# Weight feed in the feed-forward layers: paired weight splits, extra hi/lo slots placed in spare SBUF, and one fewer pair buffer in `ffn`

A Trainium2 kernel in Tile, reviewed for correctness before it was run.

## The reference

~~~python
import math
import jax, jax.numpy as jnp
from jax import lax
import numpy as np
D_MODEL = 2048
BATCH = 1
SEQ = 256
DEPTH = 2
N_A_LAYERS = DEPTH // 2
N_B_LAYERS = DEPTH - N_A_LAYERS
MEM_LEN = 256
MEM_HEADS = 4
MEM_HEAD_DIM = 128
MEM_WIDTH = MEM_HEADS * MEM_HEAD_DIM
MIX_WIDTH = D_MODEL
POOL_WIDTH = MIX_WIDTH - MEM_WIDTH
POOL_WINDOWS = (2, 4, 8, 16)
N_POOL_GROUPS = len(POOL_WINDOWS)
POOL_GROUP = POOL_WIDTH // N_POOL_GROUPS
DIFF_HEAD_DIM = 64
DIFF_V_DIM = 2 * DIFF_HEAD_DIM
DIFF_HEADS = POOL_WIDTH // DIFF_V_DIM
DIFF_QK_WIDTH = DIFF_HEADS * DIFF_HEAD_DIM
DIFF_V_WIDTH = DIFF_HEADS * DIFF_V_DIM
KV_WIDTH = 2 * DIFF_QK_WIDTH + DIFF_V_WIDTH
ROPE_THETA = 500000.0
ROPE_DIM = DIFF_HEAD_DIM // 4
D_FF = 4 * D_MODEL
Q_BLOCK = 128
EPS = 1e-6
NEG_INF = -1e30
kernel_name = 'yoco_pool_diffattn_memory_hybrid'
def rms_norm(x, g):
    xf = x.astype(jnp.float32)
    y = xf * lax.rsqrt(jnp.mean(xf * xf, axis=-1, keepdims=True) + EPS)
    return (y * g.astype(jnp.float32)).astype(x.dtype)
def rope_tables(seq):
    pos = jnp.arange(seq, dtype=jnp.float32)
    inv = ROPE_THETA ** (-(jnp.arange(ROPE_DIM // 2, dtype=jnp.float32) * 2.0) / ROPE_DIM)
    ang = pos[:, None] * inv[None, :]
    return jnp.cos(ang), jnp.sin(ang)
def partial_rope(t, cos, sin):
    half = ROPE_DIM // 2
    c = cos[None, :, None, :].astype(t.dtype)
    s = sin[None, :, None, :].astype(t.dtype)
    r1, r2, rest = t[..., :half], t[..., half:ROPE_DIM], t[..., ROPE_DIM:]
    return jnp.concatenate([r1 * c - r2 * s, r1 * s + r2 * c, rest], axis=-1)
def causal_multiscale_pool(u):
    B, S, _ = u.shape
    groups = u.astype(jnp.float32).reshape(B, S, N_POOL_GROUPS, POOL_GROUP)
    csum = jnp.cumsum(groups, axis=1)
    t = jnp.arange(S)
    outs = []
    for g, w in enumerate(POOL_WINDOWS):
        cg = csum[:, :, g]
        lag = jnp.pad(cg, ((0, 0), (w, 0), (0, 0)))[:, :S]
        count = jnp.minimum(t + 1, w).astype(jnp.float32)[None, :, None]
        outs.append((cg - lag) / count)
    mean = jnp.stack(outs, axis=2)
    return (mean - groups).astype(u.dtype)
def memory_cross_attention(q, mem, mem_norm_g, w_mem_kv, mq_g, mk_g):
    B, S, _ = q.shape
    M = mem.shape[1]
    mkv = rms_norm(mem, mem_norm_g) @ w_mem_kv
    k = mkv[..., :MEM_WIDTH].reshape(B, M, MEM_HEADS, MEM_HEAD_DIM)
    v = mkv[..., MEM_WIDTH:].reshape(B, M, MEM_HEADS, MEM_HEAD_DIM)
    q = rms_norm(q.reshape(B, S, MEM_HEADS, MEM_HEAD_DIM), mq_g)
    k = rms_norm(k, mk_g)
    s = jnp.einsum('bqhd,bkhd->bhqk', q, k).astype(jnp.float32) * (MEM_HEAD_DIM ** -0.5)
    p = jax.nn.softmax(s, axis=-1).astype(v.dtype)
    o = jnp.einsum('bhqk,bkhd->bqhd', p, v)
    return o.reshape(B, S, MEM_WIDTH)
def differential_attention(q1, q2, k1, k2, v, lam):
    B, S, H, dk = q1.shape
    dv = v.shape[-1]
    nb = S // Q_BLOCK
    scale = dk ** -0.5
    key_pos = jnp.arange(S)
    def blockify(t):
        return t.reshape(B, nb, Q_BLOCK, H, dk).transpose(1, 0, 2, 3, 4)
    def one_block(args):
        q1b, q2b, start = args
        q_pos = start + jnp.arange(Q_BLOCK)
        mask = key_pos[None, :] <= q_pos[:, None]
        def probs(qb, k):
            s = jnp.einsum('bqhd,bkhd->bhqk', qb, k).astype(jnp.float32) * scale
            return jax.nn.softmax(jnp.where(mask, s, NEG_INF), axis=-1)
        a = probs(q1b, k1) - lam * probs(q2b, k2)
        return jnp.einsum('bhqk,bkhd->bqhd', a.astype(v.dtype), v)
    starts = jnp.arange(nb) * Q_BLOCK
    out = lax.map(one_block, (blockify(q1), blockify(q2), starts))
    return out.transpose(1, 0, 2, 3, 4).reshape(B, S, H, dv)
def shared_kv(x, kv_norm, w_kv, k_norm, cos, sin):
    B, S, _ = x.shape
    kv = rms_norm(x, kv_norm) @ w_kv
    k1 = kv[..., :DIFF_QK_WIDTH].reshape(B, S, DIFF_HEADS, DIFF_HEAD_DIM)
    k2 = kv[..., DIFF_QK_WIDTH:2 * DIFF_QK_WIDTH].reshape(B, S, DIFF_HEADS, DIFF_HEAD_DIM)
    v = kv[..., 2 * DIFF_QK_WIDTH:].reshape(B, S, DIFF_HEADS, DIFF_V_DIM)
    k1 = partial_rope(rms_norm(k1, k_norm), cos, sin)
    k2 = partial_rope(rms_norm(k2, k_norm), cos, sin)
    return k1, k2, v
def squared_relu_mlp(h, w1, w2):
    z = jax.nn.relu(h @ w1)
    return (z * z) @ w2
def setup_inputs(seed: int = 0) -> dict:
    key = jax.random.key(seed)
    ks = jax.random.split(key, 20)
    f32 = jnp.float32
    def nrm(k, shape, scale):
        return jax.random.normal(k, shape, f32) * scale
    def gain(k, shape, noise=0.02):
        return 1.0 + noise * jax.random.normal(k, shape, f32)
    return {
        'x': nrm(ks[0], (BATCH, SEQ, D_MODEL), 1.0),
        'mem': nrm(ks[1], (BATCH, MEM_LEN, D_MODEL), 1.0),
        'mix_norm': gain(ks[2], (DEPTH, D_MODEL)),
        'w_in': nrm(ks[3], (DEPTH, D_MODEL, MIX_WIDTH), D_MODEL ** -0.5),
        'w_out': nrm(ks[4], (DEPTH, MIX_WIDTH, D_MODEL), 0.5 * MIX_WIDTH ** -0.5),
        'mem_norm': gain(ks[5], (DEPTH, D_MODEL)),
        'w_mem_kv': nrm(ks[6], (DEPTH, D_MODEL, 2 * MEM_WIDTH), D_MODEL ** -0.5),
        'mem_q_norm': gain(ks[7], (DEPTH, MEM_HEAD_DIM)),
        'mem_k_norm': gain(ks[8], (DEPTH, MEM_HEAD_DIM)),
        'ffn_norm': gain(ks[9], (DEPTH, D_MODEL)),
        'w_ff1': nrm(ks[10], (DEPTH, D_MODEL, D_FF), D_MODEL ** -0.5),
        'w_ff2': nrm(ks[11], (DEPTH, D_FF, D_MODEL), 0.5 * D_FF ** -0.5),
        'pool_w': nrm(ks[12], (N_A_LAYERS, N_POOL_GROUPS, POOL_GROUP, POOL_GROUP), POOL_GROUP ** -0.5),
        'pool_scale': gain(ks[13], (N_A_LAYERS, POOL_WIDTH), 0.1),
        'kv_norm': gain(ks[14], (D_MODEL,)),
        'w_kv': nrm(ks[15], (D_MODEL, KV_WIDTH), D_MODEL ** -0.5),
        'k_norm': gain(ks[16], (DIFF_HEAD_DIM,)),
        'q_norm': gain(ks[17], (N_B_LAYERS, DIFF_HEAD_DIM)),
        'diff_lambda': nrm(ks[18], (N_B_LAYERS, 4, DIFF_HEAD_DIM), 0.1),
        'subln_norm': gain(ks[19], (N_B_LAYERS, DIFF_V_DIM)),
    }
def reference(x, mem, mix_norm, w_in, w_out, mem_norm, w_mem_kv, mem_q_norm, mem_k_norm,
              ffn_norm, w_ff1, w_ff2, pool_w, pool_scale, kv_norm, w_kv, k_norm, q_norm,
              diff_lambda, subln_norm):
    B, S, _ = x.shape
    cos, sin = rope_tables(S)
    sk1 = sk2 = sv = None
    for i in range(DEPTH):
        if i == N_A_LAYERS:
            sk1, sk2, sv = shared_kv(x, kv_norm, w_kv, k_norm, cos, sin)
        u = rms_norm(x, mix_norm[i]) @ w_in[i]
        if i < N_A_LAYERS:
            a = i
            pooled = causal_multiscale_pool(u[..., :POOL_WIDTH])
            token_out = jnp.einsum('bsgc,gcd->bsgd', pooled, pool_w[a]).reshape(B, S, POOL_WIDTH) * pool_scale[a]
            mem_q = u[..., POOL_WIDTH:]
        else:
            b = i - N_A_LAYERS
            lam_init = 0.8 - 0.6 * math.exp(-0.3 * i)
            q1 = u[..., :DIFF_QK_WIDTH].reshape(B, S, DIFF_HEADS, DIFF_HEAD_DIM)
            q2 = u[..., DIFF_QK_WIDTH:2 * DIFF_QK_WIDTH].reshape(B, S, DIFF_HEADS, DIFF_HEAD_DIM)
            q1 = partial_rope(rms_norm(q1, q_norm[b]), cos, sin)
            q2 = partial_rope(rms_norm(q2, q_norm[b]), cos, sin)
            lq = diff_lambda[b].astype(jnp.float32)
            lam = jnp.exp(jnp.sum(lq[0] * lq[1])) - jnp.exp(jnp.sum(lq[2] * lq[3])) + lam_init
            o = differential_attention(q1, q2, sk1, sk2, sv, lam)
            token_out = (rms_norm(o, subln_norm[b]) * (1.0 - lam_init)).reshape(B, S, DIFF_V_WIDTH)
            mem_q = u[..., 2 * DIFF_QK_WIDTH:]
        mem_out = memory_cross_attention(mem_q, mem, mem_norm[i], w_mem_kv[i], mem_q_norm[i], mem_k_norm[i])
        x = x + jnp.concatenate([token_out, mem_out], axis=-1) @ w_out[i]
        x = x + squared_relu_mlp(rms_norm(x, ffn_norm[i]), w_ff1[i], w_ff2[i])
    return x
_drawn_inputs = setup_inputs
def setup_inputs(seed=0):
    import zlib
    import numpy as np
    out = dict(_drawn_inputs(seed))
    spreads = {}
    factors = {'mix_norm': 6.318,
     'mem_norm': 8.0,
     'mem_q_norm': 8.0,
     'mem_k_norm': 8.0,
     'ffn_norm': 3.539,
     'kv_norm': 8.0,
     'k_norm': 8.0,
     'q_norm': 8.0,
     'subln_norm': 8.0}
    for name, (base, spread) in spreads.items():
        noise = np.random.default_rng([zlib.crc32(name.encode()), seed]).standard_normal(out[name].shape)
        drawn = base * np.exp(spread * noise) if base else spread * noise
        out[name] = __import__('jax').numpy.asarray(drawn.astype(out[name].dtype))
    for name, factor in factors.items():
        out[name] = (out[name] * factor).astype(out[name].dtype)
    return out
~~~

## The kernel before

This version passed the check below.

Parts that the change does not touch are left out, as marked.

~~~python
import math
from contextlib import ExitStack
import numpy as np
import concourse.bass as bass
import concourse.tile as tile
from concourse import mybir
from concourse._compat import with_exitstack
F32 = mybir.dt.float32
F32R = mybir.dt.float32r
AF = mybir.ActivationFunctionType
ALU = mybir.AluOpType
AX = mybir.AxisListType
PSUM = bass.MemoryType.PSUM
P = 128
T = 256
NK = 16
HEADS = 12
EPS = 1e-6
LAM_INIT = 0.8 - 0.6 * math.exp(-0.3)
NH = 725
NBLK = 5796
SLOTS, AHEAD, LOADS, RAWS = 6, 3, 3, 4
PER_PART = 60
CN = 0.5 ** (1.0 / 3.0)
LNC = math.log(CN)
G_MIX, G_MEM, G_FFN, G_KV = 0, 32, 64, 96
G_PS, G_MQ, G_MK, G_QN, G_KN, G_SUB = 112, 124, 126, 128, 129, 130
G_QR, G_KR = 131, 163
NPAR = 195
C_ID, C_MASK, C_COS, C_SIN, C_INV = 0, 128, 256, 288, 320
NCST = 336
NLAM = 256
WIN = (2, 4, 8, 16)
# ... lines 34 to 40 left out
class Plan:
    def __init__(self):
        self.entries = []
        self.npos = 0
        self.jobs = []
        self.slabs = []
    def close(self):
        prep = []
        for job in self.jobs:
            prep.append(job)
            if job[0] == "S" and job[2] == 1:
                prep.append(("K", job[1]))
        self.prep = prep
        self.where = {job: i for i, job in enumerate(prep)}
        self.loads = []
        self.need = {}
        for p in prep:
            if p[0] == "S" and p[2] == 0:
                self.loads += [("S", p[1], 0), ("S", p[1], 1)]
            elif p[0] == "N" and p[1] % 2 == 0:
                self.loads.append(("N", p[1] // 2))
            self.need[p] = len(self.loads) - 1
        rows = sorted(self.loads, key=lambda r: r[0] == "N" and 8 * r[1] + 8 > self.npos)
        self.row = {r: h for h, r in enumerate(rows)}
        of = {}
        pos = 0
        for what in self.entries:
            of.setdefault(pos // 8, []).append(what)
            pos += what[4]
        self.order = []
        for r in rows:
            self.order += of[r[1]] if r[0] == "N" else self.slabs[r[1]][r[2]]
class Feed:
    def __init__(self, tc, wst, wpool, rows, plan, dry):
        self.tc, self.nc, self.wst, self.wpool, self.rows = tc, tc.nc, wst, wpool, rows
        self.plan, self.dry = plan, dry
        self.pos = 0
        self.slab_no = 0
        self.lp = self.pp = 0
        self.raw = {}
        self.split = {}
        self.t1 = None
        self.loads_ahead = LOADS
        self.t1_of = [None] * 3
        self.behind = None
        self.cast_behind = []
        self.gate = None
        if not dry:
            self.hi = wpool.tile([P, SLOTS * 512], F32R, name="hi_ring")
            self.lo = wpool.tile([P, SLOTS * 512], F32R, name="lo_ring")
            self.busy = [False] * SLOTS
            self.at = 0
    def load(self, upto):
        while self.lp < min(upto, len(self.plan.loads)):
            r = self.plan.loads[self.lp]
            h = self.plan.row[r]
            n = 1024
            if r[0] == "N":
                n = min(1024, (self.plan.npos - 8 * r[1]) * P)
                t = self.wpool.tile([P, 1024], F32, tag="raw", bufs=RAWS, name=f"raw{h}")
            elif r[2] and r[1] % 2:
                t = self.spare
            else:
                t = self.rows.tile([P, 1024], F32, tag="rows", bufs=3, name=f"slab{h}")
            if r[0] == "N":
                self.nc.sync.dma_start(t[:, 0:n], self.wst[h, :, 0:n])
            elif r[2] == 0:
                if r[1] % PER_PART == 0:
                    self.first_sum(r[1])
# ... lines 110 to 112 left out
            else:
                self.nc.sync.dma_start(t, self.wst[h])
                self.nc.gpsimd.dma_start(t[:, 0:512], self.wst[h, :, 512:1024], accum_op=ALU.add)
            self.raw[r] = t
            self.lp += 1
    def first_sum(self, n):
        i = n % len(self.t1)
        assert self.t1_of[i] is None
        self.t1_of[i] = n
        left, right = (self.wst[self.plan.row["S", n, c], :, 0:512] for c in range(2))
        self.nc.sync.dma_start(self.t1[i], left)
        self.nc.gpsimd.dma_start(self.t1[i], right, accum_op=ALU.add)
    def order(self, one, other):
        self.tc.add_manual_dep(
            one.ins, other,
            mybir.DependencyInfo(
                mybir.DependencyClass.NoSync, mybir.DependencyReason.SCHED_ONLY
            ),
        )
    def _slots(self, n):
        a = self.at if self.at + n <= SLOTS else 0
        if any(self.busy[a : a + n]):
            return None
        for i in range(a, a + n):
            self.busy[i] = True
        self.at = (a + n) % SLOTS
        return a
    def _split(self, job, src, n):
        a = self._slots(n)
        if a is None:
            return False
        hi, lo = self.hi[:, a * 512 : (a + n) * 512], self.lo[:, a * 512 : (a + n) * 512]
        self.last_cast = self.nc.scalar.copy(hi, src)
        if self.cast_behind:
            self.order(self.last_cast, self.cast_behind.pop())
        low = self.nc.vector.tensor_sub(lo, src, hi.bitcast(F32))
        if job[0] == "S":
            self.last_low = low
        if self.behind:
            self.order(low, self.behind)
            self.behind = None
        self.split[job] = (hi, lo, range(a, a + n))
        return True
    def _prepare(self, p):
        add = self.nc.vector.tensor_add
        self.load(self.plan.need[p] + 1 + self.loads_ahead)
        if p[0] == "N":
            r = ("N", p[1] // 2)
            c = p[1] % 2 * 512
            if not self._split(p, self.raw[r][:, c : c + 512], 1):
                return False
            if c:
                del self.raw[r]
            return True
        ra, rb = self.raw[("S", p[1], 0)], self.raw.get(("S", p[1], 1))
        t1 = self.t1[p[1] % len(self.t1)]
        if p[0] == "K":
            one = add(ra[:, 0:512], t1, rb[:, 512:1024])
            self.order(one, self.last_low.ins.name)
            add(ra[:, 512:1024], ra[:, 0:512], ra[:, 512:1024])
            if self.gate:
                self.order(one, self.gate)
                self.gate = None
            return True
        src, n = ((ra, 2), (t1, 1), (rb, 2), (ra, 2))[p[2]]
        if not self._split(p, src, n):
            return False
        if p[2] == 3:
            self.t1_of[p[1] % len(self.t1)] = None
            del self.raw[("S", p[1], 0)], self.raw[("S", p[1], 1)]
        return True
    def fill(self, job):
        i = self.plan.where[job]
        while self.pp < min(i + 1 + AHEAD, len(self.plan.prep)):
            if not self._prepare(self.plan.prep[self.pp]):
                assert self.pp > i
                break
            self.pp += 1
    def free(self, job):
        for i in self.split.pop(job)[2]:
            self.busy[i] = False
    def quad(self, what):
        job = ("N", self.pos // 4)
        if self.dry:
            self.plan.entries += what if isinstance(what, list) else [what]
            if self.pos % 4 == 0:
                self.plan.jobs.append(job)
            return Nothing(), Nothing()
        if self.pos % 4 == 0:
            self.fill(job)
        return self.split[job][:2]
    def block(self, what):
        hi, lo = self.quad(what)
        s = slice(self.pos % 4 * P, self.pos % 4 * P + P)
        return hi[:, s], lo[:, s]
    def used(self, n=1):
        self.pos += n
        if self.dry:
            self.plan.npos = self.pos
        elif self.pos % 4 == 0:
            self.free(("N", self.pos // 4 - 1))
    def slab(self, rows):
        if self.dry:
            self.plan.slabs.append(rows)
        self.slab_no += 1
        return self.slab_no - 1
    def job(self, n, j):
        job = ("S", n, j)
        if self.dry:
            self.plan.jobs.append(job)
            return Nothing(), Nothing()
        self.fill(job)
        return self.split[job][:2]
    def job_used(self, n, j):
        if not self.dry:
            self.free(("S", n, j))
@with_exitstack
def trunk(ctx: ExitStack, tc: tile.TileContext, *args):
    plan = Plan()
    none = Nothing()
    program(none, none, plan, True, *[none] * len(args))
    plan.close()
    program(ctx, tc, plan, False, *args)
    return plan.order
def program(ctx, tc, plan, dry, xT, memT, par, lam, cst, wst, yT):
    nc = tc.nc
    cp = ctx.enter_context(tc.tile_pool(name="cp", bufs=1))
    sp = ctx.enter_context(tc.tile_pool(name="sp", bufs=1))
    wp = ctx.enter_context(tc.tile_pool(name="wp", bufs=1))
    tp = ctx.enter_context(tc.tile_pool(name="tp", bufs=1))
    pp = ctx.enter_context(tc.tile_pool(name="pp", bufs=1, space=PSUM))
    nc.scalar.preload_act_table_set("natural_log_exp_and_others")
    feed = Feed(tc, wst, wp, tp, plan, dry)
    acc = {}
    pend = {}
    now = [0]
    def at(d, fn, rank=1):
        pend.setdefault(now[0] + d, []).append((rank, fn))
    def tick():
        now[0] += 1
        for _, fn in sorted(pend.pop(now[0], []), key=lambda x: x[0]):
            fn()
    def flush():
        while pend:
            tick()
    def vt(name):
        return tp.tile([P, T], F32, tag="v", bufs=6, name=name)
    def mmt(name):
        return pp.tile([P, 512], F32, tag="mm", bufs=3, name=name)
# ... lines 262 to 265 left out
    param = cp.tile([P, NPAR], F32, name="param")
    const = cp.tile([P, NCST], F32, name="const")
    memraw = sp.tile([P, NK, T], F32, tag="S1", name="memraw")
    resid = cp.tile([P, NK, T], F32, name="resid")
# ... lines 270 to 272 left out
    def load_x(k, n):
        nc.sync.dma_start(resid[:, k : k + n, :], xT[:, k : k + n, :])
    if not dry:
        feed.load(1)
    load_mem(0, 1)
    load_mem(1, 1)
    if not dry:
        feed.load(2)
    load_mem(2, 2)
    if not dry:
        feed.load(3)
    load_mem(4, 4)
    nc.sync.dma_start(param[:, 0:G_MEM], par[:, 0:G_MEM])
    nc.sync.dma_start(param[:, G_MEM + NK :], par[:, G_MEM + NK :])
    if not dry:
        feed.load(4)
    ident = const[:, C_ID : C_ID + P]
    ones_d = cp.tile([P, P], F32, name="ones_d")
    ones_h = cp.tile([P, 2], F32, name="ones_h")
    eps = cp.tile([P, 1], F32, name="eps")
    lnc = cp.tile([P, 1], F32, name="lnc")
# ... lines 294 to 297 left out
    warm = pp.tile([P, P], F32, tag="st", bufs=1, name="warm")
    ones_c = nc.const_aps.tensor(1.0, (P, P), F32)
    for _ in range(10):
        nc.tensor.matmul(warm, ones_c, ones_c, start=True, stop=True)
    def gcol(c):
        return param[:, c : c + 1]
    def rsqrt(out, mean):
# ... lines 305 to 311 left out
        stt(t2, mean, EPS, t, ALU.add, ALU.mult)
        stt(out, t2, 3.0 * CN * CN, h, ALU.subtract, ALU.mult, reverse0=True)
    def rsqrt_cols(out, v, parts=None):
        n = v.shape[-1]
        w = [tp.tile([P, 16], F32, tag="w8", bufs=8, name="rc")[:, :n] for _ in range(4)]
# ... lines 317 to 324 left out
        nc.vector.tensor_mul(w[3], w[2], v)
        stt(out, w[3], 3.0 * CN * CN, w[1], ALU.subtract, ALU.mult, reverse0=True)
    def stat(name):
        return pp.tile([P, T], F32, tag="st", bufs=1, name=name)
# ... lines 329 to 331 left out
    def split_plain(dst, src):
        nc.scalar.copy(dst[:, 0:T], src)
        nc.vector.tensor_sub(dst[:, T : 2 * T], src, dst[:, 0:T].bitcast(F32))
    def a_part(ps, w, l, n, ks, xs, first=True, last=True, between=None):
        ks = list(ks)
        i = 0
# ... lines 338 to 391 left out
    def rstd_from(name):
        st = stat("st_" + name)
        nc.tensor.matmul(st, ones_d, acc[name], start=True, stop=True)
        r = cp.tile([P, T], F32, tag="r_" + name, name="r_" + name)
        rsqrt(r, st)
        return r
    def columns(name, tag="st"):
        st = pp.tile([P, T], F32, tag=tag, bufs=1, name="tc_" + name)
# ... lines 400 to 404 left out
        v = tp.tile([P, 2], F32, tag="m2", bufs=12, name="cv")
        nc.vector.tensor_scalar_add(v, st[:, 0:4].rearrange("p (a b) -> p a b", b=2)[:, :, 0], EPS)
        col = cp.tile([P, 2], F32, tag="c_" + name, name="c_" + name)
        rsqrt_cols(col, v)
        col2 = cp.tile([P, 2], F32, tag="d_" + name, name="d_" + name)
        nc.vector.tensor_mul(col2, col, col)
        return col, col2
    def key_rows(ps, cols, d):
        n = 512 // d
        raw = tp.tile([P, 2, 512], F32, tag="rows", bufs=3, name="krow")
        v = tp.tile([P, 2, n], F32, tag="w16", bufs=6, name="kv")
        for t in range(2):
# ... lines 417 to 419 left out
            sq = tp.tile([P, 512], F32, tag="rowsq", bufs=1, name="ksq")
# ... lines 421 to 426 left out
        y = tp.tile([P, 2 * n], F32, tag="w16", bufs=6, name="ky")
# ... lines 428 to 433 left out
    def query_rows(ps, cols, d):
        raw = tp.tile([P, 2, 512], F32, tag="rows", bufs=3, name="qrow")
        n = 512 // d
        v = tp.tile([P, 2 * n], F32, tag="w16", bufs=6, name="qv")
        for t in range(2):
            nc.scalar.copy(by_head(raw[:, t, :], d), by_map(ps[t], d))
            sq = tp.tile([P, 512], F32, tag="rowsq", bufs=1, name="qsq")
# ... lines 441 to 450 left out
    def query_scale(v, cols):
        n = v.shape[-1] // 2
        y = tp.tile([P, 2 * n], F32, tag="y16", bufs=3, name="qy")
# ... lines 454 to 459 left out
    def rope(raw, tabs):
        for t in range(2):
            rows = raw[:, t, :].rearrange("p (h d) -> p h d", d=64)
            c, s = (x[:, 16 * t : 16 * t + 16].unsqueeze(1) for x in tabs)
            a = tp.tile([P, 8, 16], F32, tag="rope_a", bufs=2, name="ra")
            b = tp.tile([P, 8, 16], F32, tag="rope_b", bufs=2, name="rb")
# ... lines 466 to 473 left out
    def rope_tables(g, name):
        tabs = []
        for i, c in enumerate((C_COS, C_SIN)):
            t = cp.tile([P, 32], F32, name=f"{name}{i}")
# ... lines 478 to 484 left out
    def turn_rows(raw, i, dst, g, low=None):
        t4 = pp.tile([P, 2, T], F32, tag="ot"[i // 2 % 2], bufs=1, name="tr")
        for c in range(2):
            for t in range(2):
                nc.tensor.transpose(
                    t4[:, c, t * P : t * P + P], raw[:, t, (i + c) * P : (i + c) * P + P], ident
                )
        nc.scalar.activation(dst, t4, AF.Copy, scale=g)
        if low is not None:
            stt(low, t4, g, dst.bitcast(F32), ALU.mult, ALU.subtract)
    def split_rows(hi, lo, ps, cols):
        nc.scalar.activation(hi, ps, AF.Copy, scale=cols)
        stt(lo, ps, cols, hi.bitcast(F32), ALU.mult, ALU.subtract)
    def mem_query(src, gq, cols):
        q = vt("mq")
        sq = vt("mq_sq")
        ql = tp.tile([P, T], F32R, tag="acc", bufs=1, name="mq_lo")
# ... lines 502 to 505 left out
        y = tp.tile([P, 2], F32, tag="m2", bufs=12, name="mq_y")
        def stats():
            st = stat("st_mq")
            for t in range(2):
                nc.tensor.matmul(
                    st[:, 2 * t : 2 * t + 2], sq[:, t * P : t * P + P], ones_h,
                    start=True, stop=True,
                )
            v2 = tp.tile([P, 2], F32, tag="m2", bufs=12, name="mq_v")
# ... lines 515 to 520 left out
    def mem_head(q, y, k, v, e, pT, out, lag, pv_lag=6, tag="s"):
        def product(out, a, b, first, last):
            nc.tensor.matmul(out, a[0], b[0], start=first, stop=False)
            nc.tensor.matmul(out, a[0], b[1], start=False, stop=False)
            nc.tensor.matmul(out, a[1], b[0], start=False, stop=last)
        def scores():
            s = pp.tile([P, 2, T], F32, tag=tag, bufs={"s": 2, "mm": 3}[tag], name="ms")
            for t in range(2):
                product(s[:, t, :], [x[:, t * P : t * P + P] for x in q], k, True, True)
            m = tp.tile([P, 2], F32, tag="m2", bufs=12, name="mm_max")
            nc.vector.tensor_reduce(out=m, in_=s, axis=AX.X, op=ALU.max, negate=True)
            nc.vector.tensor_mul(m, m, y)
            z = tp.tile([P, 2], F32, tag="m2", bufs=12, name="mm_sum")
# ... lines 534 to 538 left out
            zr = tp.tile([P, 2], F32, tag="m2", bufs=12, name="mm_rec")
# ... lines 540 to 542 left out
        def turn():
            t4 = pp.tile([P, 2, T], F32, tag="t", bufs=1, name="mt")
# ... lines 545 to 551 left out
        def pv():
            o = pp.tile([P, T], F32, tag="o", bufs=1, name="mo")
# ... lines 554 to 560 left out
    def mem_gain(l):
        g = cp.tile([P, 1], F32, tag=f"mqg{l}", name=f"mqg{l}")
        nc.vector.tensor_scalar_mul(g, gcol(G_MQ + l), 128.0 ** -0.5)
        return g
    def add_square(key, src, first, act=False):
        if first:
            acc[key] = tp.tile([P, T], F32, tag="acc", bufs=1, name="acc")
# ... lines 568 to 575 left out
    def later_square(n):
        if n == 0:
            acc["x"] = tp.tile([P, T], F32, tag="acc", bufs=1, name="acc")
# ... lines 579 to 583 left out
    def resid_add(ps, n):
        nc.vector.tensor_add(resid[:, n, :], resid[:, n, :], ps[:, 0:T])
        return nc.vector.tensor_add(resid[:, n, :], resid[:, n, :], ps[:, T : 2 * T])
    def resid_done(n, splits, square=True):
        for dst, g in splits:
            split_gain(dst[:, n, :], resid[:, n, :], gcol(g + n))
        if square:
            add_square("x", resid[:, n, :], n == 0)
    def ffn(l, xs, tags, done):
        z = sp.tile([P, 4, 2, 1024], F32R, tag=tags[0], name=f"z{l}")
        room = sp.tile([P, 8192], F32, tag=tags[1], name=f"room{l}")
        z_more = sp.tile([P, 2, 2, 1024], F32R, tag="big", name=f"zb{l}")
        staged = sp.tile([P, 2, 1024], F32, tag="big2", name=f"stage{l}")
        outs = [room[:, 512 * j : 512 * j + 512] for j in range(2)]
        feed.t1 = [room[:, 1024 + 512 * j : 1536 + 512 * j] for j in range(3)]
        two_y = room[:, 2560:3584].rearrange("p (a c) -> p a c", a=2)
        feed.spare = room[:, 3584:4608]
        keep = [room[:, 4608 + 512 * j : 5120 + 512 * j] for j in range(7)]
        for tag in ("acc2", "rowsq"):
            keep.append(tp.tile([P, 512], F32, tag=tag, bufs=1, name="keep"))
        r = []
        banks = []
        cnt = [0]
        done_pairs = set()
        pair_free = [True] * 6
        S1, S3, S2, S4, A12, A22, A11, A21 = range(8)
        def pair(i):
            i = i % 6
            return z[:, i] if i < 4 else z_more[:, i - 4]
        class Chunks:
            def __getitem__(self, at):
                _, k, c = at
                k = 48 + k
                half = pair(k // 2)[:, :, 512 + 256 * (1 - k % 2) : 768 + 256 * (1 - k % 2)]
                if c == slice(None):
                    return half
                return half[:, 0 if c.start == 0 else 1, :]
        def evict(ps):
            x = outs[cnt[0] % 2]
            cnt[0] += 1
            nc.scalar.copy(x, ps)
            return x
        def when(ready, fn):
            fn() if ready() else at(1, lambda: when(ready, fn))
        def convert(i):
            u = staged[:, i % 2, :]
# ... lines 630 to 632 left out
            def combine():
                twice = block(A21).unsqueeze(1).to_broadcast([P, 2, P])
                nc.vector.tensor_sub(
                    block(S1, 2).rearrange("p (a c) -> p a c", a=2), twice,
                    block(A22, 2).rearrange("p (a c) -> p a c", a=2),
                )
                nc.vector.tensor_sub(block(S2), block(S1), block(A11))
                nc.vector.tensor_add(block(S4), block(A12), block(S2))
                at(1, lambda: when(lambda: pair_free[i % 6], high))
            def high():
                pair_free[i % 6] = False
                nc.scalar.copy(pair(i)[:, 0, 0:n], u[:, 0:n])
                at(1, low)
            def low():
                nc.vector.tensor_sub(
                    pair(i)[:, 1, 0:n], u[:, 0:n], pair(i)[:, 0, 0:n].bitcast(F32)
                )
                done_pairs.add(i)
            combine()
        def up_tile(i, ps, between=None):
            a_part(ps, "w_ff1", l, i, range(NK), xs, between=between)
            if i == 0:
                r.append(rstd_from("x"))
                at(3, lambda: r.append(columns("x", "o")[1]))
                at(6, lambda: nc.scalar.activation(r[0], r[0], AF.Square))
            out = nc.scalar.copy(two_y[:, 1 - i % 2, :], ps)
            if i == 3 and not dry:
                feed.cast_behind = [out.ins.name] * 3
            if i % 2 == 0:
                return
            left, right = two_y[:, :, 0:T], two_y[:, :, T : 2 * T]
            d = 0 if i == 63 else 1
            def add():
# ... lines 666 to 673 left out
            at(1 + d, square)
        def down_tile(n, ps, between=None):
            ks = range(56, 64)
            assert all(k // 2 in done_pairs for k in ks)
            if n >= 3:
                c_tile(ps, "w_ff2", l, n, ks, Chunks())
                x = outs[cnt[0] % 2]
                nc.vector.tensor_mul(x[:, 0:T], ps[:, 0:T], r[0])
                nc.vector.tensor_add(resid[:, n, :], resid[:, n, :], x[:, 0:T])
                done(n)
                return
            a_part(ps, "w_ff2", l, n, ks, Chunks(), between=between)
            x = evict(ps)
# ... lines 687 to 692 left out
        def bank():
            return pp.tile([P, 512], F32, tag="st", bufs=1, name="x_bank")
        started = set()
        def product(p, g, end, a, hi, lo):
            ps = banks[p]
            new = (g, p) not in started
            again = dict(skip_group_check=True) if back[p] else {}
            nc.tensor.matmul(ps, a[1], hi, start=new, stop=False, **again)
            started.add((g, p))
            nc.tensor.matmul(ps, a[0], hi, start=False, stop=False, **again)
            nc.tensor.matmul(ps, a[0], lo, start=False, stop=end, **again)
        def slab_jobs(g, i, again, end):
            k = 2 * i
            first = 2 if g == 0 else 0
            n = feed.slab(
                [
                    [("w_ff2", l, k, c, 4), ("w_ff2", l, k + 1, c, 4)]
                    for c in (first, first + 1)
                ]
            )
# ... lines 713 to 721 left out
            def run(j):
                hi, lo = feed.job(n, j)
                for c, (p, a) in enumerate(sides[j]):
                    s = slice(512 * c, 512 * c + 512)
                    assert holds[p] == g
                    product(p, g, end, side(a), hi[:, s], lo[:, s])
                feed.job_used(n, j)
                if j == 3 and not again and i < 28:
                    pair_free[i % 6] = True
            return run
        def open_banks():
            tags = (("mm", 3), ("mm", 3), ("mm", 3), ("s", 2), ("s", 2), ("o", 1), ("t", 1))
            for p, (tag, bufs) in enumerate(tags):
                banks.append(pp.tile([P, 512], F32, tag=tag, bufs=bufs, name=f"p{p}"))
        holds = [0] * 7
# ... lines 737 to 739 left out
        def restore(p, g):
            if (g, p) in saved:
                x = saved.pop((g, p))
                nc.scalar.copy(banks[p], x)
                keep.append(x)
                back[p] = True
            holds[p] = g
        def swap(j, g):
            for p in of_job[j]:
                x = keep.pop(0)
                nc.scalar.copy(x, banks[p])
                saved[1 - g, p] = x
# ... lines 752 to 754 left out
        def close_left(j):
            add, sub = nc.vector.tensor_add, nc.vector.tensor_sub
            if j == 0:
                left["u"], left["c11"] = keep.pop(0), keep.pop(0)
                nc.scalar.copy(left["u"], banks[0])
                add(left["c11"], left["u"], banks[1])
            elif j == 1:
                left["v"] = keep.pop(0)
                nc.scalar.copy(left["v"], banks[2])
            elif j == 2:
                left["c12"] = keep.pop(0)
                add(left["c12"], left["v"], banks[4])
                sub(left["c12"], left["c12"], left["u"])
# ... lines 768 to 776 left out
            if j == 3:
                rows = ((left["c11"], 0), (left["c12"], 0), (u, 1), (v, 1))
                for i, (c, t) in enumerate(rows):
                    at(1 + i, lambda c=c, t=t: scale_rows(c, t))
                at(5, lambda: turns.extend(range(4)))
        def scale_rows(c, t):
            nc.scalar.activation(c, c, AF.Copy, scale=r[1][:, t : t + 1])
        def turn_left(h):
# ... lines 785 to 795 left out
            def add():
                two = x.rearrange("p (c t) -> p c t", c=2)
                nc.vector.tensor_add(resid[:, c : c + 2, :], resid[:, c : c + 2, :], two)
            at(1, add)
        def finish_banks():
            p1, p2, p5, p6, p3, p7, p4 = banks
            low = tp.tile([P, 2, 512], F32, tag="rows", bufs=3, name="c_a")
            upp = tp.tile([P, 2, 512], F32, tag="rows", bufs=3, name="c_b")
# ... lines 804 to 817 left out
            def turn(h):
                c = 8 + 2 * h
                t4 = pp.tile([P, 2, T], F32, tag="ot"[h % 2], bufs=1, name="ct")
                for e in range(2):
                    n = (2 * h + e) // 4
                    w = (2 * h + e) % 4 * P
                    for t, side in enumerate((upp, low)):
                        nc.tensor.transpose(t4[:, e, t * P : t * P + P], side[:, n, w : w + P], ident)
                nc.vector.tensor_add(resid[:, c : c + 2, :], resid[:, c : c + 2, :], t4)
# ... lines 827 to 830 left out
        slabs = []
        for h, first in enumerate((0, 1, 0, 1, 0, 1, 1)):
            for g in (first, 1 - first):
                slabs += [(g, 4 * h + i, g == first) for i in range(4)]
        slabs += [(0, i, False) for i in range(28, 32)]
        jobs = [(s, j) for s in range(len(slabs)) for j in range(4)]
        runs = {}
        def one_job():
            s, j = jobs.pop(0)
            g, i, again = slabs[s]
            end = s + 1 == len(slabs) or slabs[s + 1][0] != g
            if j == 0:
                runs[s] = slab_jobs(g, i, again, end)
            runs[s](j)
            if end and s + 1 < len(slabs):
                if g == 1 and i == 27:
                    at(1, lambda: close_left(j))
                else:
# ... lines 849 to 852 left out
        def due(tiles, least=0):
            n = 0
            while len(jobs) > 8:
                s, j = jobs[0]
                if tiles_at(s) + j * (tiles_at(s + 1) - tiles_at(s)) / 4 > tiles and n >= least:
                    break
                one_job()
# ... lines 860 to 862 left out
        open_banks()
        feed.loads_ahead = 4
        for i in range(4, 64):
            due(i, 2)
            if turns:
                turn_left(turns.pop(0))
                due(i, 1)
            up_tile(i, bank(), lambda b, i=i: due(i + b / 16) if b > 0 and b % 4 == 0 else None)
        due(64)
        assert len(jobs) == 8 and not turns
        feed.loads_ahead = LOADS
        def last():
            for n in range(8):
                for _ in range((4, 2, 2, 0, 0, 0, 0, 0)[n]):
                    one_job()
                    tick()
                if n == 2:
                    finish_banks()
                down_tile(n, bank() if n < 3 else mmt("ff2"))
        return last
    big = sp.tile([P, 4096], F32, tag="big", name="big0")
    big2 = sp.tile([P, 2048], F32, tag="big2", name="ebuf0")
    ups = [big[:, i * 816 : i * 816 + 816].rearrange("p (c t) -> p c t", c=3) for i in range(2)]
    sbs = [
        big[:, 1632 + i * 816 : 1632 + i * 816 + 816].rearrange("p (c t) -> p c t", c=3)
# ... lines 888 to 894 left out
    mems = sp.tile([P, NK, 512], F32R, tag="S0", name="mems0")
    xs = sp.tile([P, NK, 512], F32R, tag="S2", name="xs0")
# ... lines 897 to 900 left out
    def two_squares(key, src, k):
        two = src[:, k : k + 2, :].rearrange("p a t -> p (a t)")
        if k == 0:
            acc[key] = tp.tile([P, 2 * T], F32, tag="acc2", bufs=1, name="acc2")
            one = nc.scalar.activation(acc[key], two, AF.Square)
            if key == "mem" and not dry:
                feed.order(one, feed.last_cast.ins.name)
            return
        sq = tp.tile([P, 512], F32, tag="rowsq", bufs=1, name="sq2")
        nc.scalar.activation(sq, two, AF.Square)
        nc.vector.tensor_add(acc[key], acc[key], sq)
        if k == NK - 2:
            both, acc[key] = acc[key], tp.tile([P, T], F32, tag="acc", bufs=1, name="acc")
            nc.vector.tensor_add(acc[key], both[:, 0:T], both[:, T : 2 * T])
    nc.vector.tensor_scalar_mul(mems[:, 0, 0:T], memraw[:, 0, :], gcol(G_MEM))
    one = stt(
        mems[:, 0, T : 2 * T], memraw[:, 0, :], gcol(G_MEM), mems[:, 0, 0:T].bitcast(F32),
        ALU.mult, ALU.subtract,
    )
    if not dry:
        feed.behind = one.ins.name
    kps = [mmt("mk0") for _ in range(2)]
    vps = [pp.tile([P, 512], F32, tag="s", bufs=2, name="mv0") for _ in range(2)]
    mem_c = []
    for k in range(NK):
        if k + 1 < NK:
            mem_chunk(k + 1)
        if k % 2 == 1 and k + 7 < NK:
            load_mem(k + 7, min(2, NK - k - 7))
        if k % 2 == 1:
            load_x(k - 1, 2)
        if k == 11:
            nc.sync.dma_start(const, cst)
        if k % 2 == 0 and k >= 2:
            two_squares("mem", memraw, k - 2)
        if k >= 6:
# ... lines 937 to 940 left out
    pooled = sp.tile([P, NK, 512], F32R, tag="S1", name="pooled")
# ... lines 942 to 944 left out
    cat = sp.tile([P, NK, 512], F32R, tag="S0", name="cat0")
# ... lines 946 to 952 left out
    mv = tp.tile([P, 2, 512], F32R, tag="rows", bufs=3, name="mv0")
# ... lines 954 to 958 left out
    ld = tp.tile([P, 2], F32, tag="m2", bufs=12, name="ld")
# ... lines 960 to 963 left out
    le = tp.tile([P, 2], F32, tag="m2", bufs=12, name="le")
    nc.scalar.activation(le, ld, AF.Exp)
    nlam = cp.tile([P, 1], F32, name="nlam")
# ... lines 967 to 970 left out
    ps = [mmt("mq0"), pp.tile([P, 512], F32, tag="o", bufs=1, name="mq0")]
    for k in range(NK):
# ... lines 973 to 976 left out
        if k == 12:
            x_r.append(rstd_from("x"))
            x_c.extend(columns("x"))
        wide_step(ps, ("w_in", 0, k, 3, 4), xs, k)
    rows0, v0 = query_rows(ps, x_c, P)
    y0 = query_scale(v0, x_c)
    mq0 = tp.tile([P, 4, T], F32R, tag="rows", bufs=3, name="mq0")
# ... lines 984 to 1022 left out
    def group_w(g):
        for n in range(3):
            tag, bufs = ("s", 2) if n < 2 else ("o", 1)
            ps = pp.tile([P, 512], F32, tag=tag, bufs=bufs, name="pw")
# ... lines 1027 to 1036 left out
    def out_tiles(l, cat, lead, ks, fx, between, later):
        def tile_bank(n):
            if n in (3, 4):
                return pp.tile([P, 512], F32, tag="s", bufs=2, name="wo")
# ... lines 1041 to 1077 left out
    fx = sp.tile([P, NK, 512], F32R, tag="S2", name="fx0")
# ... lines 1079 to 1082 left out
    x_kv = sp.tile([P, NK, 512], F32R, tag="S2", name="x_kv")
# ... lines 1084 to 1087 left out
    x_mx = sp.tile([P, NK, 512], F32R, tag="S0", name="x_mx")
    for n in range(NK):
        at(14 + 2 * n, lambda n=n: split_gain(x_mx[:, n, :], resid[:, n, :], gcol(G_MIX + 16 + n)))
    kv = sp.tile([P, 4096], F32, tag="big", name="kv1")
    kv2 = sp.tile([P, 2048], F32, tag="big2", name="vv1")
# ... lines 1093 to 1097 left out
    mems1 = sp.tile([P, NK, 512], F32R, tag="S1", name="mems1")
    def mem_again(p):
        t = wp.tile([P, 4, T], F32, tag="raw", bufs=4, name="memraw1")
# ... lines 1101 to 1110 left out
    qcol = cp.tile([P, 1], F32, name="qcol")
    nc.vector.tensor_scalar_mul(qcol, gcol(G_QN), 0.125)
    def pair_of_banks(c, name):
        if c % 2:
            return [pp.tile([P, 512], F32, tag="s", bufs=2, name=name) for _ in range(2)]
# ... lines 1116 to 1137 left out
    att = sp.tile([P, 8192], F32, tag="S2", name="att")
# ... lines 1139 to 1144 left out
    cat1 = sp.tile([P, NK, 512], F32R, tag="S1", name="cat1")
    mk1_lo = cat1[:, 12:16, 0:T]
    mv1_lo = cat1[:, 12:16, T : 2 * T].rearrange("p h (a d) -> p h a d", a=2)
    mv1 = tp.tile([P, 2, 512], F32R, tag="rows", bufs=3, name="mv1")
    mk1 = tp.tile([P, 4, T], F32R, tag="rows", bufs=3, name="mk1")
# ... lines 1150 to 1177 left out
    gsub = cp.tile([P, 1], F32, name="gsub")
    nc.vector.tensor_scalar_mul(gsub, gcol(G_SUB), 1.0 - LAM_INIT)
    def diff_head(h, q, y, lag, turn_lag, pv_lag, back_lag):
        e1, e0, a, aT = e1b[h % 2], e0b[h % 2], ab[h % 2], aTb[h % 2]
        yh = y.rearrange("p (t h m) -> p t h m", t=2, m=2)[:, :, h % 4, :]
        ez = tp.tile([P, 2], F32, tag="ez", bufs=6, name="ez")
        def scores():
            s = [pp.tile([P, 3, P], F32, tag="s", bufs=2, name=f"s{m}") for m in range(2)]
# ... lines 1186 to 1192 left out
            mx3 = tp.tile([P, 2, 3], F32, tag="m6", bufs=4, name="mx3")
# ... lines 1194 to 1201 left out
            mx = tp.tile([P, 2, 2], F32, tag="m4", bufs=6, name="mx")
            nc.vector.tensor_mul(mx, mx3[:, :, 0:2].rearrange("p m t -> p t m"), yh)
            z = tp.tile([P, 2, 2], F32, tag="m4", bufs=6, name="z")
# ... lines 1205 to 1210 left out
            zr = tp.tile([P, 2], F32, tag="m2", bufs=12, name="zr")
# ... lines 1212 to 1216 left out
        def turn():
            t3 = pp.tile([P, 384], F32, tag="t", bufs=1, name="dt")
# ... lines 1219 to 1221 left out
        def pv():
            o = pp.tile([P, 2, P], F32, tag="o", bufs=1, name="do")
# ... lines 1224 to 1231 left out
            ss = tp.tile([P, 2], F32, tag="m2", bufs=12, name="o_ss")
# ... lines 1233 to 1237 left out
            v = tp.tile([P, 2], F32, tag="m2", bufs=12, name="o_v")
            stt(v, ss, 1.0 / P, ez, ALU.mult, ALU.add)
            yo = tp.tile([P, 2], F32, tag="m2", bufs=12, name="o_y")
# ... lines 1241 to 1243 left out
            def back():
                f = pp.tile([P, T], F32, tag="st", bufs=1, name="o_t")
# ... lines 1246 to 1268 left out
    pT1 = tp.tile([P, 2, T], F32R, tag="acc2", bufs=1, name="pT1")
    pT1_lo = tp.tile([P, 2, T], F32R, tag="rowsq", bufs=1, name="pT1_lo")
# ... lines 1271 to 1286 left out
    fx1 = sp.tile([P, NK, 512], F32R, tag="S0", name="fx1")
# ... lines 1288 to 1325 left out
def kernel(**inputs):
# ... lines 1327 to 1339 left out
    args = [
        nc.dram_tensor(n, v.shape, mybir.dt.from_np(v.dtype), kind="ExternalInput").ap()
        for n, v in arrays.items()
    ]
    args.append(nc.dram_tensor("in_w", (NH, P, 1024), F32, kind="ExternalInput").ap())
    args.append(nc.dram_tensor("out_y", (P, NK, T), F32, kind="ExternalOutput").ap())
# ... lines 1346 to 1365 left out
~~~

## The change

Inside the feed-forward layers, two neighbouring `N` jobs are split into high and low parts by one 1024-column pair of instructions (a `D` prep) in place of two 512-column pairs. The feed also gets one more double slot, in the second half of `z_more`, and a single slot for the `t1` jobs, in the `acc2` and `rowsq` tiles. To make room, the squared activations rotate through five pair buffers instead of six. The two `outs` buffers are folded into the `keep` list, which now lies wholly in `room`.

~~~diff
--- before.py
+++ after.py
@@ -43,22 +43,30 @@
         self.entries = []
         self.npos = 0
         self.jobs = []
         self.slabs = []
+        self.wide = set()
     def close(self):
         prep = []
+        self.where = {}
         for job in self.jobs:
+            if job[0] == "N" and job[1] % 2 == 0 and {job, ("N", job[1] + 1)} <= self.wide:
+                self.where[job] = self.where["N", job[1] + 1] = len(prep)
+                prep.append(("D", job[1]))
+                continue
+            if job in self.where:
+                continue
+            self.where[job] = len(prep)
             prep.append(job)
             if job[0] == "S" and job[2] == 1:
                 prep.append(("K", job[1]))
         self.prep = prep
-        self.where = {job: i for i, job in enumerate(prep)}
         self.loads = []
         self.need = {}
         for p in prep:
             if p[0] == "S" and p[2] == 0:
                 self.loads += [("S", p[1], 0), ("S", p[1], 1)]
-            elif p[0] == "N" and p[1] % 2 == 0:
+            elif p[0] in "ND" and p[1] % 2 == 0:
                 self.loads.append(("N", p[1] // 2))
             self.need[p] = len(self.loads) - 1
         rows = sorted(self.loads, key=lambda r: r[0] == "N" and 8 * r[1] + 8 > self.npos)
         self.row = {r: h for h, r in enumerate(rows)}
@@ -87,10 +95,12 @@
         self.gate = None
         if not dry:
             self.hi = wpool.tile([P, SLOTS * 512], F32R, name="hi_ring")
             self.lo = wpool.tile([P, SLOTS * 512], F32R, name="lo_ring")
-            self.busy = [False] * SLOTS
+            self.busy = [False] * (SLOTS + 3)
             self.at = 0
+            self.more = None
+        self.in_ffn = False
     def load(self, upto):
         while self.lp < min(upto, len(self.plan.loads)):
             r = self.plan.loads[self.lp]
             h = self.plan.row[r]
@@ -128,21 +138,32 @@
             mybir.DependencyInfo(
                 mybir.DependencyClass.NoSync, mybir.DependencyReason.SCHED_ONLY
             ),
         )
-    def _slots(self, n):
-        a = self.at if self.at + n <= SLOTS else 0
-        if any(self.busy[a : a + n]):
+    def _slots(self, job, n):
+        ext = job in self.plan.wide and self.more is not None
+        if job[0] == "S" and n == 1 and ext:
+            places = [SLOTS + 2]
+        else:
+            last = SLOTS + 2 if ext and n == 2 else SLOTS
+            first = (self.at + n - 1) // n * n
+            places = [(first + i) % last for i in range(0, last, n)]
+        free = [a for a in places if not any(self.busy[a : a + n])]
+        if not free:
             return None
+        a = free[0]
         for i in range(a, a + n):
             self.busy[i] = True
-        self.at = (a + n) % SLOTS
-        return a
+        if a < SLOTS + 2:
+            self.at = a + n
+        if a < SLOTS:
+            return range(a, a + n), [x[:, a * 512 : (a + n) * 512] for x in (self.hi, self.lo)]
+        return range(a, a + n), self.more[0] if n == 2 else self.more[1]
     def _split(self, job, src, n):
-        a = self._slots(n)
-        if a is None:
+        got = self._slots(job, n)
+        if got is None:
             return False
-        hi, lo = self.hi[:, a * 512 : (a + n) * 512], self.lo[:, a * 512 : (a + n) * 512]
+        slots, (hi, lo) = got
         self.last_cast = self.nc.scalar.copy(hi, src)
         if self.cast_behind:
             self.order(self.last_cast, self.cast_behind.pop())
         low = self.nc.vector.tensor_sub(lo, src, hi.bitcast(F32))
@@ -150,13 +171,23 @@
             self.last_low = low
         if self.behind:
             self.order(low, self.behind)
             self.behind = None
-        self.split[job] = (hi, lo, range(a, a + n))
+        self.split[job] = (hi, lo, slots)
         return True
     def _prepare(self, p):
         add = self.nc.vector.tensor_add
         self.load(self.plan.need[p] + 1 + self.loads_ahead)
+        if p[0] == "D":
+            r = ("N", p[1] // 2)
+            one, two = ("N", p[1]), ("N", p[1] + 1)
+            if not self._split(one, self.raw[r], 2):
+                return False
+            del self.raw[r]
+            hi, lo, (a, b) = self.split[one]
+            for job, s, c in ((one, a, 0), (two, b, 512)):
+                self.split[job] = (hi[:, c : c + 512], lo[:, c : c + 512], (s,))
+            return True
         if p[0] == "N":
             r = ("N", p[1] // 2)
             c = p[1] % 2 * 512
             if not self._split(p, self.raw[r][:, c : c + 512], 1):
@@ -196,8 +227,10 @@
         if self.dry:
             self.plan.entries += what if isinstance(what, list) else [what]
             if self.pos % 4 == 0:
                 self.plan.jobs.append(job)
+                if self.in_ffn:
+                    self.plan.wide.add(job)
             return Nothing(), Nothing()
         if self.pos % 4 == 0:
             self.fill(job)
         return self.split[job][:2]
@@ -219,8 +252,9 @@
     def job(self, n, j):
         job = ("S", n, j)
         if self.dry:
             self.plan.jobs.append(job)
+            self.plan.wide.add(job)
             return Nothing(), Nothing()
         self.fill(job)
         return self.split[job][:2]
     def job_used(self, n, j):
@@ -592,36 +626,38 @@
     def ffn(l, xs, tags, done):
         z = sp.tile([P, 4, 2, 1024], F32R, tag=tags[0], name=f"z{l}")
         room = sp.tile([P, 8192], F32, tag=tags[1], name=f"room{l}")
         z_more = sp.tile([P, 2, 2, 1024], F32R, tag="big", name=f"zb{l}")
+        one_more = [tp.tile([P, 512], F32R, tag=t, bufs=1, name="t1_" + t) for t in ("acc2", "rowsq")]
+        feed.more = ([z_more[:, 1, e, :] for e in range(2)], one_more)
+        feed.in_ffn = True
         staged = sp.tile([P, 2, 1024], F32, tag="big2", name=f"stage{l}")
-        outs = [room[:, 512 * j : 512 * j + 512] for j in range(2)]
-        feed.t1 = [room[:, 1024 + 512 * j : 1536 + 512 * j] for j in range(3)]
-        two_y = room[:, 2560:3584].rearrange("p (a c) -> p a c", a=2)
-        feed.spare = room[:, 3584:4608]
-        keep = [room[:, 4608 + 512 * j : 5120 + 512 * j] for j in range(7)]
-        for tag in ("acc2", "rowsq"):
-            keep.append(tp.tile([P, 512], F32, tag=tag, bufs=1, name="keep"))
+        feed.t1 = [room[:, 512 * j : 512 * j + 512] for j in range(3)]
+        two_y = room[:, 1536:2560].rearrange("p (a c) -> p a c", a=2)
+        feed.spare = room[:, 2560:3584]
+        keep = [room[:, 3584 + 512 * j : 4096 + 512 * j] for j in range(9)]
         r = []
         banks = []
-        cnt = [0]
         done_pairs = set()
-        pair_free = [True] * 6
+        pair_free = [True] * 5
         S1, S3, S2, S4, A12, A22, A11, A21 = range(8)
         def pair(i):
-            i = i % 6
-            return z[:, i] if i < 4 else z_more[:, i - 4]
+            i = i % 5
+            return z[:, i] if i < 4 else z_more[:, 0]
         class Chunks:
             def __getitem__(self, at):
                 _, k, c = at
                 k = 48 + k
                 half = pair(k // 2)[:, :, 512 + 256 * (1 - k % 2) : 768 + 256 * (1 - k % 2)]
                 if c == slice(None):
                     return half
                 return half[:, 0 if c.start == 0 else 1, :]
+        def free_tile():
+            x = keep.pop(0)
+            keep.append(x)
+            return x
         def evict(ps):
-            x = outs[cnt[0] % 2]
-            cnt[0] += 1
+            x = free_tile()
             nc.scalar.copy(x, ps)
             return x
         def when(ready, fn):
             fn() if ready() else at(1, lambda: when(ready, fn))
@@ -637,11 +673,11 @@
                     block(A22, 2).rearrange("p (a c) -> p a c", a=2),
                 )
                 nc.vector.tensor_sub(block(S2), block(S1), block(A11))
                 nc.vector.tensor_add(block(S4), block(A12), block(S2))
-                at(1, lambda: when(lambda: pair_free[i % 6], high))
+                at(1, lambda: when(lambda: pair_free[i % 5], high))
             def high():
-                pair_free[i % 6] = False
+                pair_free[i % 5] = False
                 nc.scalar.copy(pair(i)[:, 0, 0:n], u[:, 0:n])
                 at(1, low)
             def low():
                 nc.vector.tensor_sub(
@@ -676,9 +712,9 @@
             ks = range(56, 64)
             assert all(k // 2 in done_pairs for k in ks)
             if n >= 3:
                 c_tile(ps, "w_ff2", l, n, ks, Chunks())
-                x = outs[cnt[0] % 2]
+                x = free_tile()
                 nc.vector.tensor_mul(x[:, 0:T], ps[:, 0:T], r[0])
                 nc.vector.tensor_add(resid[:, n, :], resid[:, n, :], x[:, 0:T])
                 done(n)
                 return
@@ -726,9 +762,9 @@
                     assert holds[p] == g
                     product(p, g, end, side(a), hi[:, s], lo[:, s])
                 feed.job_used(n, j)
                 if j == 3 and not again and i < 28:
-                    pair_free[i % 6] = True
+                    pair_free[i % 5] = True
             return run
         def open_banks():
             tags = (("mm", 3), ("mm", 3), ("mm", 3), ("s", 2), ("s", 2), ("o", 1), ("t", 1))
             for p, (tag, bufs) in enumerate(tags):
@@ -877,8 +913,10 @@
                     one_job()
                     tick()
                 if n == 2:
                     finish_banks()
+                if n == 7:
+                    feed.in_ffn = False
                 down_tile(n, bank() if n < 3 else mmt("ff2"))
         return last
     big = sp.tile([P, 4096], F32, tag="big", name="big0")
     big2 = sp.tile([P, 2048], F32, tag="big2", name="ebuf0")
~~~

## The check

The check is the build for the chip, then a run in the instruction-level simulator with its race detector on. The run must end, and the outputs must be finite and agree with the reference within bounds. The ways it can end:

A. it passes
B. a data race: two accesses to the same memory (SBUF, PSUM or DRAM) that nothing orders, a PSUM bank conflict among them
C. a semaphore race: a wait that different increments can meet, or an increment or clear that is not ordered with a wait and can change what the wait sees
D. deadlock or hang: instructions wait on each other for ever, whether the build finds the cycle, the simulator stops, or the run times out
E. NaN or inf turns up in an output or on the way
F. wrong values: finite, but they differ from the reference by more than the check allows
G. a read of memory that was never written or still holds another tile's data, or an access out of bounds
H. the build refuses the kernel: no space, an operand or instruction that the hardware rules do not allow, or a check of the builder such as low-precision accumulation
I. the chip stops the program with an error

## The review, before the run

**Plan bookkeeping.** In `close`, both jobs of a `D` share one `where` index, and the second is skipped by `if job in self.where`. The load test `p[0] in "ND"` still fetches one raw row per even job. `_prepare` gives each half its own slot tuple, so the halves are freed separately. Safe.

**Slot search.** Double slots start only at even places 0, 2, 4, 6. S jobs with n=1 use slot 8 alone, and consecutive ones are five preps apart against `AHEAD = 3`. A half-held `D` blocks one double place of four, so `assert self.pp > i` holds.

**Pairs.** Five buffers suffice. Pairs 28–31 land at 3, 4, 0, 1 and are distinct. Pair i waits for pair i−5 through `pair_free`, and `when` retries. Safe.

**`room`.** 3·512 + 1024 + 1024 + 9·512 = 8192 columns, an exact fit. `free_tile` rotates over unpopped tiles. After the last bank swap several should remain, though part of that code is hidden. Tile orders the overlaps.

**`acc2` and `rowsq`.** They were already held by `keep` during `ffn`. The new tiles end with the last slab's job 1.

**Numerics.** The split arithmetic is unchanged and the shapes match: [P,1024] from `z_more[:, 1, e, :]` and [P,512] from `one_more`.

**Lifetime of `feed.more`: the place to trust least.** It is set at the start of `ffn` and never cleared. `_slots` tests only `job in self.plan.wide and self.more is not None`. Before `ffn(0)` it is None, so the prefetch of that layer's first wide jobs stays in the ring. Before `ffn(1)` it still names layer 0's `z_more`. By then tag `big`, which has one buffer, has passed to `kv1`.

`fill` runs three preps ahead, so the last w_out jobs of layer 1 prepare wide jobs before `ffn(1)` replaces `feed.more`. The counts are:
- N blocks before `ffn(0)`: 128 + 256 + 36 + 256 = 676, so its first job is 169.
- `ffn` takes 1024 + 64 blocks, which is 272 jobs, so layer 1 starts at job 441.
- w_kv, w_mem_kv, w_in and w_out take 1024 blocks, or 256 jobs, so `ffn(1)` starts at job 697.
- Job 697 is odd and stays single. `D698` is prepared at `fill(695)` and `D700` at `fill(696)`, both still in w_out.

At `fill(695)` three consecutive ring slots s, s+1, s+2 are busy:
- s=2 or 3: `first` is 6, slot 6 is free, and `D698` takes it.
- s=0 or 1: `D698` takes 4, `at` becomes 6, and `D700` takes 6.
- s=4: `D698` takes 2. Place 4 is half busy, so `D700` takes 6.
- s=5: places 2 and 4 serve, and this is the only escape.

Following the tail of `ffn(0)` from each double place that `D424` may hold, with job 3 of slab 57 run after job 424, gives s = 1, 1, 3, 3. The stale slot is used in every one.

The split is then written to layer 0's `z_more`, and up tile 0 of layer 1 reads it in matmuls against `fx1`. The release of that tile depends on all its accessors, these matmuls included. `kv1` needs the same slot for its first write. `kv1` feeds the layer 1 attention, then `cat1`, w_out and `fx1`, on which those matmuls wait. So `kv1` waits for a release that waits on `kv1`, and scheduling cannot finish.

`feed.in_ffn = False` at n == 7 does not help. It only keeps the last down tile's jobs, and layer 1's jobs before `ffn(1)`, out of `wide`.

**Rest.** If Tile instead rejected use of an old tile, it would show as H or G. No semaphores are hand-written, so races are unlikely.

A 6%, B 2%, C 1%, D 79%, E 1%, F 3%, G 4%, H 4%, I 0%

Forecast: D

## The result

The version deadlocked.

~~~text
DeadlockException: Deadlock detected!
Tile kv1_8287 (needed by I-8646, InstActivation from kernel.py::526) is waiting for a slot of tag 'big' of pool 'sp' (bufs=1); all of that tag's slots are held by zb0_2607.
Tile tr_8850 (needed by I-8851, InstMatmult from kernel.py::523) is waiting for a slot of tag 'o' of pool 'pp' (bufs=1); all of that tag's slots are held by tr_8641.
Tile tr_8856 (needed by I-8857, InstMatmult from kernel.py::523) is waiting for a slot of tag 't' of pool 'pp' (bufs=1); all of that tag's slots are held by tr_8647.
Tile v1_9305 (needed by I-9311, InstMatmult from kernel.py::411) is waiting for a slot of tag 's' of pool 'pp' (bufs=2); all of that tag's slots are held by v1_8965, v1_8966.
Tile raw387_9347 (needed by I-9348, InstDMACopy from kernel.py::116) is waiting for a slot of tag 'raw' of pool 'wp' (bufs=4); all of that tag's slots are held by raw383_9265, raw384_9283, raw385_9307, raw386_9327.
If the tiles on a line above must be live at the same time, raise bufs= for their tag or give some of them another tag.
  line 1384, in kernel: with tile.TileContext(nc) as tc:
~~~

## The repair

A later version passed the same check. Against the failing version:

~~~diff
--- before.py
+++ after.py
@@ -909,19 +909,19 @@
         feed.loads_ahead = LOADS
         def last():
             for n in range(8):
                 for _ in range((4, 2, 2, 0, 0, 0, 0, 0)[n]):
                     one_job()
                     tick()
                 if n == 2:
                     finish_banks()
                 if n == 7:
-                    feed.in_ffn = False
+                    feed.in_ffn, feed.more = False, None
                 down_tile(n, bank() if n < 3 else mmt("ff2"))
         return last
     big = sp.tile([P, 4096], F32, tag="big", name="big0")
     big2 = sp.tile([P, 2048], F32, tag="big2", name="ebuf0")
     ups = [big[:, i * 816 : i * 816 + 816].rearrange("p (c t) -> p c t", c=3) for i in range(2)]
     sbs = [
         big[:, 1632 + i * 816 : 1632 + i * 816 + 816].rearrange("p (c t) -> p c t", c=3)
         for i in range(2)
     ]
~~~

## Why

**The lines at fault.** `feed.more = ([z_more[:, 1, e, :] for e in range(2)], one_more)` is set at the start of `ffn`, and nothing clears it. `_slots` trusts it through `ext = job in self.plan.wide and self.more is not None`. Before `ffn(0)` it is None. Between `ffn(0)` and `ffn(1)` it still names `z_more` of layer 0, the tile `zb0`. That tile sits in tag `big`, which the message gives as bufs=1.

**How a stale access arises.** `fill` prepares three preps past the current job.
- 676 blocks precede `ffn(0)`, so its first job is 169. Its 1088 blocks make 272 jobs, and the next 1024 blocks make 256, so `ffn(1)` starts at job 697.
- Job 697 is single because 696 is not wide. `fill(695)` therefore reaches `D698` and `fill(696)` reaches `D700`, both still in layer 1's w_out.
- Take one start, `D424` in place 6. Hand counting the tail of `ffn(0)` from there, with job 3 of slab 57 run after job 424, puts `D436` at 6 and job 438 at slot 4. After 257 further singles, job 695 is at slot 3.
- Slots 3, 4 and 5 are then busy, `at` is 6 and `first` is 6. `D698` takes place 6, and `_slots` returns `self.more[0]`, which lies in `zb0`.

**The cycle.** In code order the first tile is `zb0_2607`, written in `ffn(0)`. Then comes `kv1_8287`, the next tile of tag `big`. After it come the split into `zb0` in w_out and the layer 1 up-tile matmuls that read it.

A tile is released only after all its accessors, so `zb0` waits for that split and those matmuls. `kv1` cannot make its first write until `zb0` is released. The matmuls need `fx1`, which lies downstream of layer 1's attention and so of `kv1`. The split is also out of reach, because its raw row is 469 and raw tiles are first written in code order. The message shows the feed stopped at `raw387`.

**The other lines of the message.** Line 526 counts out to `nc.scalar.activation(dst, t4, AF.Copy, scale=g)` in `turn_rows`, and line 523 to the transpose above it. I-8646 cannot write `kv1`, and `tr_8641` and `tr_8647` keep banks `o` and `t`. `tr_8850` and `tr_8856`, later in code, wait for those banks. Rows 383 to 386 hold jobs 526 to 533, so all four `raw` buffers are held well before job 697. These lines, and the one on tag `s`, fit as consequences of the first, and none of them needs more buffers.

**The repair.** One line changes: `feed.in_ffn, feed.more = False, None` at n == 7. `in_ffn` was already cleared there, so the new effect is `feed.more = None`.

The jobs of down tile 7 are not wide, and every wide job of the layer has been prepared by then. Nothing of that layer loses the extra slots. `ext` is then false until the next `ffn` sets `more`, so `D698` and `D700` use the ring. In the start traced above they take slots 0–1 and 2–3. Where no place is free for a job still ahead, `fill` simply breaks off and tries again later.

This cures the fault, since no job prepared after that point is placed in `zb0`. The five pair buffers, the `keep` list laid wholly in `room`, the `D` preps and the extra slots are all unchanged in the version that passed, so they were not to blame.

**Not settled.** The message names the holder but not the late accessor; that comes from the code and the count. Only one start of the tail is worked out here. The lines that evacuate the `v1` banks are left out above.

## On a chip

As written there is no program to run, because the build stops while it allocates slots; this rests on the tool message. Whether the same late write into fixed addresses would spoil live data on a chip was not run, and it depends on the last reads of `kv1`, which are partly in lines left out.

## The review in hindsight

The review was right, in letter and in cause. The step that decided it was asking how long `feed.more` stays valid: "It is set at the start of `ffn` and never cleared." It then set the three-prep look-ahead of `fill` against the job numbers and found `D698` and `D700` prepared in w_out. It also named `kv1` as the tile that would wait, which the message confirms.

Its results for the four starts (s = 1, 1, 3, 3) come out again on recounting from the code. The review gave them without working, so a reader has to repeat the count to check them.

It closed the cycle through the up-tile matmuls alone. The message shows a second barrier it did not mention: the raw loads had stopped at row 387, so the split that would write `zb0` could not be reached either.

## What to carry to other kernels

When a helper that outlives a phase is lent part of that phase's tile, find the line that takes the loan back, and compare it with how far the helper runs ahead. A prefetch of a few steps can cross into the next phase's jobs before that phase has replaced the reference. In a tag with one buffer, any access to the old tile that comes after its successor's first write in code can close a cycle, since the release waits for every accessor. In a slot deadlock, start from the line whose holder is earliest in code; the full banks and raw buffers here were consequences, and the repair raised no `bufs=`.
